# A change to a kernel

A Trainium2 kernel in raw Bass for eight cores. Each change is traced through the code before it is run; then its result is given, and at the end why.

## The inputs

From the reference program:

~~~python
D_MODEL = 2048
BATCH = 4
SEQ = 2048
DEPTH = 1
DEC_BATCH = 128
DEC_SEQ = 4
PAST_LEN = 16384
PAGE_SIZE = 128
CHUNK = 128
HEAD_DIM_A = 128
D_A = D_MODEL
H_A = D_A // HEAD_DIM_A
D_B = D_MODEL
K_CONV = 31
D_FF = 5632
EPS = 1e-6
SPLITS = (D_A, 2 * D_A, 2 * D_A + D_B, 2 * D_A + 2 * D_B, 2 * D_A + 2 * D_B + D_MODEL)
D_IN = 2 * D_A + 2 * D_B + 2 * D_MODEL
kernel_name = "hybrid_gmlp_conformer_conv_decode_step"
def setup_inputs(seed: int = 0) -> dict:
    key = jax.random.key(seed)
    ks = jax.random.split(key, 24)
    f32 = jnp.float32
    def nrm(k, shape, scale):
        return jax.random.normal(k, shape, f32) * scale
    def gain(k, shape):
        return 1.0 + 0.02 * jax.random.normal(k, shape, f32)
    L = DEPTH
    return {
        "x_prompt": nrm(ks[0], (BATCH, SEQ, D_MODEL), 1.0),
        "x_sample": nrm(ks[1], (DEC_BATCH, DEC_SEQ, D_MODEL), 1.0),
        "cache_conv": nrm(ks[2], (L, DEC_BATCH, K_CONV - 1, D_B), 0.5),
        "ffn1_norm": gain(ks[3], (L, D_MODEL)),
        "ffn1_w_gu": nrm(ks[4], (L, D_MODEL, 2 * D_FF), D_MODEL ** -0.5),
        "ffn1_w_down": nrm(ks[5], (L, D_FF, D_MODEL), D_FF ** -0.5),
        "mix_norm": gain(ks[6], (L, D_MODEL)),
        "w_in": nrm(ks[7], (L, D_MODEL, D_IN), D_MODEL ** -0.5),
        "w_s": nrm(ks[8], (L, H_A, CHUNK, CHUNK), CHUNK ** -0.5),
        "b_s": gain(ks[9], (L, H_A, CHUNK)),
        "ln_v_g": gain(ks[10], (L, D_A)),
        "ln_v_b": nrm(ks[11], (L, D_A), 0.02),
        "w_pa": nrm(ks[12], (L, D_A, D_MODEL), D_A ** -0.5),
        "w_dw": nrm(ks[13], (L, K_CONV, D_B), K_CONV ** -0.5),
        "b_dw": nrm(ks[14], (L, D_B), 0.02),
        "ln_c_g": gain(ks[15], (L, D_B)),
        "ln_c_b": nrm(ks[16], (L, D_B), 0.02),
        "w_pb": nrm(ks[17], (L, D_B, D_MODEL), D_B ** -0.5),
        "w_out": nrm(ks[18], (L, D_MODEL, D_MODEL), D_MODEL ** -0.5),
        "ffn2_norm": gain(ks[19], (L, D_MODEL)),
        "ffn2_w_gu": nrm(ks[20], (L, D_MODEL, 2 * D_FF), D_MODEL ** -0.5),
        "ffn2_w_down": nrm(ks[21], (L, D_FF, D_MODEL), D_FF ** -0.5),
        "final_norm": gain(ks[22], (D_MODEL,)),
    }
~~~

## The kernel

This version passes the check below. Parts that the changes do not touch are left out, as marked.

~~~python
import numpy as np
import concourse.bass as bass
import concourse.mybir as mybir
from concourse.bass_utils import run_bass_kernel_spmd
F32 = mybir.dt.float32
BF16 = mybir.dt.bfloat16
AF = mybir.ActivationFunctionType
ALU = mybir.AluOpType
D = 2048
KC = 16
DFF = 5632
NT = 1118
NB = 1088
EPS = 1e-6
ENGS = ["pe", "act", "dve", "pool", "sp"]
SEG_A = [(0, 364), (364, 364), (728, 390)]
SEG_B = [(0, 364), (364, 364), (728, 360)]
XOFF = [0, 23296, 46592]
PV_F1, PV_MIX, PV_F2, PV_FIN, PV_LCG, PV_LCB, PV_LVG, PV_LVB = range(8)
PV_BDW = 8 * 16
NPV = 8 * 16 + 64
NSLOT = 4
SLOT_B = 8192
SKEW = 3
OFF_PV = 0
OFF_ONES = OFF_PV + NPV * 4
OFF_EPS = OFF_ONES + 256
OFF_WST = OFF_EPS + 16
OFF_MS = OFF_WST + 4096
OFF_MSKC = OFF_MS + 2048
OFF_VST = OFF_MSKC + 128
OFF_MV = OFF_VST + 1728
OFF_RS = OFF_MV + 80
OFF_NM = OFF_RS + 48
OFF_SLOTS = 9280
assert OFF_NM + 48 <= OFF_SLOTS
OFF_A = OFF_SLOTS + NSLOT * SLOT_B
OFF_V = OFF_A
OFF_US = OFF_A + 36864
OFF_B = OFF_A + 71680
OFF_T = OFF_B + 71552
T_BYTES = 27520
ARENA_B = OFF_T + T_BYTES
class Plan:
    def __init__(self):
        self.q = {e: [] for e in ENGS}
        self.n = {e: 0 for e in ENGS}
        self.waited = {e: {} for e in ENGS}
        self.dcnt = {}
        self.needed = {e: set() for e in ENGS}
    def wait(self, eng, ev):
        if ev is None:
            return
        k, v = ev
        if self.waited[eng].get(k, 0) >= v:
            return
        self.waited[eng][k] = v
        if k in self.needed:
            self.needed[k].add(v)
        self.q[eng].append(("wait", k, v))
    def op(self, eng, fn, deps=()):
        for d in deps:
            self.wait(eng, d)
        self.n[eng] += 1
        self.q[eng].append(("op", fn, self.n[eng]))
        return (eng, self.n[eng])
    def dma(self, eng, out, in_, semkey, deps=()):
        for d in deps:
            self.wait(eng, d)
        c = self.dcnt.get(semkey, 0) + 16
        self.dcnt[semkey] = c
        self.q[eng].append(("dma", out, in_, semkey))
        return (semkey, c)
    def last(self, eng):
        return (eng, self.n[eng]) if self.n[eng] > 0 else None
class Ring:
    def __init__(self, items):
        self.items = items
        self.i = 0
        self.free = [[] for _ in items]
    def get(self):
        idx = self.i % len(self.items)
        self.i += 1
        return idx, self.items[idx], list(self.free[idx])
    def release(self, idx, events):
        self.free[idx] = [e for e in events if e is not None]
def build_program():
    nc = bass.Bass("TRN2", target_bir_lowering=False)
    def din(name, shape):
        return nc.dram_tensor(name, shape, F32, kind="ExternalInput").ap()
    def dout(name, shape):
        return nc.dram_tensor(name, shape, F32, kind="ExternalOutput").ap()
    xin = [din("xin%d" % s, [128, KC, SEG_A[s][1]]) for s in range(3)]
    cache = din("cache", [16, 30, D])
    cachep = din("cachep", [128, KC, 4, 128])
    pv_d = din("pv", [128, NPV])
    mskc_d = din("mskc", [128, 32])
    wp_d = din("wp", [128, KC, 144])
    maskt_d = din("maskt", [128, 128])
    masks_d = din("masks", [94, 64])
    wst_d = din("wst", [128, 16, 128])
    wcol_d = din("wcol", [94, 16, 4])
    bsr_d = din("bsr", [1, D])
    lnvg_d = din("lnvg", [1, D])
    lnvb_d = din("lnvb", [1, D])
    w_gu1 = din("w_gu1", [44, 128, 4096])
    w_dn1 = din("w_dn1", [32, 128, 2816])
    w_v = din("w_v", [8, 128, 4096])
    w_u = din("w_u", [8, 128, 4096])
# ... lines 110 to 112 left out
    w_out = din("w_out", [8, 128, 4096])
    w_gu2 = din("w_gu2", [44, 128, 4096])
    w_dn2 = din("w_dn2", [32, 128, 2816])
    y_o = dout("y", [128, KC, NB])
    vlast_o = dout("vlast", [128, D])
    vsamp_o = dout("vsamp", [64, D])
    cst_o = dout("cst", [128, KC, 94])
    csso_o = dout("csso", [16, 26, D])
    xsp = [nc.dram_tensor("xsp%d" % s, [128, KC, SEG_A[s][1]], F32, kind="Internal").ap() for s in range(3)]
    gd = nc.dram_tensor("gd", [KC, 128, 4, 280], BF16, kind="Internal").ap()
    cd = nc.dram_tensor("cd", [KC, 128, 4, 272], BF16, kind="Internal").ap()
    P = Plan()
    with nc.sbuf_tensor("arena", [128, ARENA_B // 4], F32) as arena, \
            nc.psum_tensor("ps", [128, 8, 512], F32) as ps:
        def view(off, shape, dt=F32):
            esz = 4 if dt == F32 else 2
            n = int(np.prod(shape))
            a = arena[:, off // 4:(off + n * esz) // 4]
            if dt != F32:
                a = a.bitcast(dt)
            if len(shape) == 2:
                a = a.rearrange("p (a b) -> p a b", a=shape[0])
            elif len(shape) == 3:
                a = a.rearrange("p (a b c) -> p a b c", a=shape[0], b=shape[1])
            return a
        PV = view(OFF_PV, [NPV])
        ONES = view(OFF_ONES, [128], BF16)
        EPSV = view(OFF_EPS, [4])
        WST = view(OFF_WST, [16, 128], BF16)
        MS = view(OFF_MS, [16, 64], BF16)
        MSKC = view(OFF_MSKC, [32])
        VST = view(OFF_VST, [9, 48])
        MV = view(OFF_MV, [9, 2])
        RS = view(OFF_RS, [9])
        NM = view(OFF_NM, [9])
        slots = [view(OFF_SLOTS + i * SLOT_B, [4096], BF16) for i in range(NSLOT)]
        X1 = [view(OFF_A + XOFF[s], [KC, SEG_A[s][1]]) for s in range(3)]
        X2 = [view(OFF_B + XOFF[s], [KC, SEG_B[s][1]]) for s in range(3)]
        H = view(OFF_B, [KC, NT], BF16)
        HID1 = view(OFF_B + 35776, [11, NT], BF16)
        CN = view(OFF_B + 35776, [KC, NB], BF16)
        H2 = view(OFF_US, [KC, NB], BF16)
        HID2 = view(OFF_A, [11, NB], BF16)
        V = view(OFF_V, [9, D], BF16)
        MM_ = view(OFF_V, [KC, NB], BF16)
        US = view(OFF_US, [KC, NB], BF16)
        RSTD = view(OFF_T, [1120])
        SQR = Ring([view(OFF_T + 4480 + i * 784, [392], BF16) for i in range(4)])
        TMPS = Ring([view(OFF_T + 7616 + i * 1568, [392]) for i in range(3)])
        banks = Ring([ps[:, b, :] for b in range(6)])
        stat_banks = Ring([ps[:, b, :] for b in (6, 7)])
        wring = Ring(slots)
        def mm(out, lhsT, rhs, start, stop, deps=()):
            return P.op("pe", lambda e: e.matmul(out, lhsT, rhs, start=start, stop=stop), deps)
        def act(out, in_, func, deps=(), **kw):
            return P.op("act", lambda e: e.activation(out=out, in_=in_, func=func, **kw), deps)
        def tt(out, in0, in1, op, deps=()):
            return P.op("dve", lambda e: e.tensor_tensor(out=out, in0=in0, in1=in1, op=op), deps)
        def ts(out, in0, s1, s2, op0, op1, deps=()):
            return P.op("dve", lambda e: e.tensor_scalar(out=out, in0=in0, scalar1=s1, scalar2=s2,
                                                         op0=op0, op1=op1), deps)
        def stt(out, in0, scalar, in1, op0, op1, deps=()):
            return P.op("dve", lambda e: e.scalar_tensor_tensor(out=out, in0=in0, scalar=scalar, in1=in1,
                                                                op0=op0, op1=op1), deps)
        def recip(out, in_, deps=()):
            return P.op("dve", lambda e: e.reciprocal(out=out, in_=in_), deps)
        def memset(out, val, deps=()):
            return P.op("dve", lambda e: e.memset(out, val), deps)
        def pvc(g, k):
            return PV[:, g * 16 + k:g * 16 + k + 1]
        def wload(src, n, after=()):
            idx, slot, free = wring.get()
            ev = P.dma("pool", slot[:, 0:n], src, "w%d" % idx, deps=free + list(after))
            return idx, slot, ev
        def wk(slot):
            return slot[:, 0:4096].rearrange("p (k n) -> p k n", n=256)
        e_ones = memset(ONES, 1.0)
        e_eps = memset(EPSV, EPS)
        e_mv = memset(MV, 1.0)
        x_ev = {}
        def load_tokens(s):
            for g in range(4):
                x_ev[(s, g)] = P.dma("sp", X1[s][:, 4 * g:4 * g + 4, :], xin[s][:, 4 * g:4 * g + 4, :],
                                     "x%d_%d" % (s, g))
        load_tokens(0)
        ev_pv = P.dma("sp", PV, pv_d, "c_pv")
        load_tokens(1)
        load_tokens(2)
        def rms_steps(gidx, Xs, Hout, segs, s, xdep, out):
            x0, n = segs[s]
            st = {}
            def square(k):
                si, sq, sfree = SQR.get()
                ea = act(sq[:, 0:n], Xs[s][:, k, 0:n], AF.Square, deps=[xdep(s, k)] + sfree)
                st[k] = (si, sq, ea)
            def step(k):
                def run():
                    if k == 0:
                        bi, bk, bfree = stat_banks.get()
                        st["bank"] = (bi, bk)
                        for q in range(3):
                            square(q)
                    else:
                        bfree = []
                    if k + 3 < KC:
                        square(k + 3)
                    si, sq, ea = st[k]
                    bi, bk = st["bank"]
                    lm = mm(bk[:, 0:n], ONES, sq[:, 0:n], k == 0, k == KC - 1, deps=[ea, e_ones] + bfree)
                    SQR.release(si, [lm])
                    st["mm"] = lm
                return run
            def finish():
                bi, bk = st["bank"]
                ea = act(RSTD[:, x0:x0 + n], bk[:, 0:n], AF.Sqrt, deps=[st["mm"], e_eps], bias=EPSV[:, 0:1],
                         scale=1.0 / D)
                stat_banks.release(bi, [ea])
                er = recip(RSTD[:, x0:x0 + n], RSTD[:, x0:x0 + n], deps=[ea])
                for k in range(KC):
                    o = Hout[:, k, x0:x0 + n] if Hout is not None else Xs[s][:, k, 0:n]
                    out[(s, k)] = stt(o, Xs[s][:, k, 0:n], pvc(gidx, k), RSTD[:, x0:x0 + n], ALU.mult, ALU.mult,
                                      deps=[er, ev_pv])
            return [step(k) for k in range(KC)] + [finish]
        def run_steps(steps, n):
            for _ in range(min(n, len(steps))):
                steps.pop(0)()
        def ffn(w_gu, w_dn, segs, Hv, HID, Xs, hready, seg_steps, tail_steps, dn_seg, x_final, hook):
            hid = {}
            hid_free = {0: None, 1: None, 2: None}
            def unit(slot, lev, jj, s, steps):
                x0, n = segs[s]
                W = wk(slot)
                gi_, bg, gfree = banks.get()
                ui_, bu, ufree = banks.get()
                lg = lu = None
                for k in range(KC):
                    lg = mm(bg[:, 0:n], W[:, k, 0:128], Hv[:, k, x0:x0 + n], k == 0, k == KC - 1,
                            deps=[lev, hready[(s, k)]] + (gfree if k == 0 else []))
                ti, tmp, tfree = TMPS.get()
                ea = act(tmp[:, 0:n], bg[:, 0:n], AF.Silu, deps=[lg] + tfree)
                banks.release(gi_, [ea])
                run_steps(steps, 3)
                for k in range(KC):
                    lu = mm(bu[:, 0:n], W[:, k, 128:256], Hv[:, k, x0:x0 + n], k == 0, k == KC - 1,
                            deps=(ufree if k == 0 else []))
                ed = tt(HID[:, jj, x0:x0 + n], tmp[:, 0:n], bu[:, 0:n], ALU.mult, deps=[ea, lu, hid_free[s]])
                banks.release(ui_, [ed])
                TMPS.release(ti, [ed])
                hid[s] = ed
                run_steps(steps, 3)
                return lu
            def down(W, m, mi, s, lev):
                x0, n = segs[s]
                bi, bk, bfree = banks.get()
                ld = None
                for jj in range(11):
                    ld = mm(bk[:, 0:n], W[:, jj, mi * 128:(mi + 1) * 128], HID[:, jj, x0:x0 + n], jj == 0, jj == 10,
                            deps=[lev, hid[s]] + (bfree if jj == 0 else []))
                ed = stt(Xs[s][:, m, 0:n], bk[:, 0:n], 0.5, Xs[s][:, m, 0:n], ALU.mult, ALU.add, deps=[ld])
                banks.release(bi, [ed])
                hid_free[s] = ld
                return ld, ed
            for gi in range(4):
                if gi == 0:
                    held = []
                    for jj in range(SKEW):
                        held.append(wload(w_gu[jj], 4096, after=hook("w", jj)))
                    for s in range(3):
                        for jj in range(SKEW):
                            wi, slot, lev = held[jj]
                            lu = unit(slot, lev, jj, s, seg_steps.get(s + 1, []) if s < 2 else [])
                            if s == 2:
                                wring.release(wi, [lu])
                        if s < 2:
                            run_steps(seg_steps.get(s + 1, []), 99)
                for jj in range(SKEW if gi == 0 else 0, 11):
                    wi, slot, lev = wload(w_gu[gi * 11 + jj], 4096)
                    lu = None
                    for s in range(3):
                        lu = unit(slot, lev, jj, s, [])
                    wring.release(wi, [lu])
                nm = 8 if gi < 3 else 8 - dn_seg
                for mp in range(nm):
                    wi, slot, lev = wload(w_dn[gi * 8 + mp], 2816)
                    W = slot[:, 0:2816].rearrange("p (j n) -> p j n", n=256)
                    ld = None
                    for mi in range(2):
                        for s in range(3):
                            ld, ed = down(W, mp * 2 + mi, mi, s, lev)
                            if gi == 3:
                                x_final[(s, mp * 2 + mi)] = ed
                    wring.release(wi, [ld])
                hook("g", gi)
                if gi == 3:
                    held = []
                    for mp in range(nm, 8):
                        held.append((mp,) + wload(w_dn[gi * 8 + mp], 2816))
                    for s in range(3):
                        for (mp, wi, slot, lev) in held:
                            W = slot[:, 0:2816].rearrange("p (j n) -> p j n", n=256)
                            for mi in range(2):
                                ld, ed = down(W, mp * 2 + mi, mi, s, lev)
                                x_final[(s, mp * 2 + mi)] = ed
                                if s > 0:
                                    run_steps(tail_steps[s - 1], 3)
                            if s == 2:
                                wring.release(wi, [ld])
                        if s > 0:
                            run_steps(tail_steps[s - 1], 99)
                        hook("s", s)
        h1 = {}
        steps1 = {s: rms_steps(PV_F1, X1, H, SEG_A, s, lambda s_, k: x_ev[(s_, k // 4)], h1) for s in range(3)}
        x1f = {}
        hm = {}
        stepsm = {s: rms_steps(PV_MIX, X1, H, SEG_A, s, lambda s_, k: x1f[(s_, k)], hm) for s in range(3)}
        sp_ev = {}
        DN_SEG = 3
        cst = {}
        def hook1(what, i):
            if what == "w":
                return [] if i == 0 else [x_ev[(i - 1, 3)]]
            if what == "g" and i == 0:
                o = OFF_T + 12320
                WSTT = view(o, [16, 128])
                MT = view(o + 8192, [128])
                MSK = view(o + 8704, [64])
                WCOL = view(o + 8960, [16, 4])
                g_ev = P.last("pe")
                c_ev = None
                for dst, src in ((MSKC, mskc_d), (MT, maskt_d), (MSK[0:94], masks_d), (WCOL[0:94], wcol_d),
                                 (WSTT, wst_d)):
                    c_ev = P.dma("sp", dst, src, "c1", deps=[g_ev])
                cst["ev"] = c_ev
                cst["v"] = (WSTT, MT, MSK, WCOL)
                P.dma("sp", csso_o, cache[:, 4:30, :], "o_csso")
            if what == "g" and i == 1:
                WSTT, MT, MSK, WCOL = cst["v"]
                tt(WST, WSTT, MT.unsqueeze(1).to_broadcast([128, 16, 128]), ALU.mult, deps=[cst["ev"]])
                cst["done"] = tt(MS[0:94].rearrange("p h (i s) -> p h i s", s=16),
                                 WCOL[0:94].unsqueeze(3).to_broadcast([94, 16, 4, 16]),
                                 MSK[0:94].rearrange("p (i s) -> p i s", s=16).unsqueeze(1)
                                 .to_broadcast([94, 16, 4, 16]), ALU.mult)
            if what == "g" and i == 3:
                m1 = 16 - 2 * DN_SEG
                for s in range(3):
                    sp_ev[(s, 0)] = P.dma("sp", xsp[s][:, 0:m1, :], X1[s][:, 0:m1, :], "xsa%d" % s,
                                          deps=[x1f[(s, m1 - 1)]])
            if what == "s":
                m1 = 16 - 2 * DN_SEG
                sp_ev[(i, 1)] = P.dma("sp", xsp[i][:, m1:16, :], X1[i][:, m1:16, :], "xsb%d" % i,
                                      deps=[x1f[(i, 15)]])
            return []
        run_steps(steps1[0], 99)
        ffn(w_gu1, w_dn1, SEG_A, H, HID1, X1, h1, {1: steps1[1], 2: steps1[2]}, stepsm, DN_SEG, x1f, hook1)
        o = OFF_US
        WD = []
        for _i in range(2):
            WD.append(view(o, [4, 9, 128], BF16)); o += 9216
        CNPR = Ring([view(o + i * 2176, [4, 272], BF16) for i in range(2)]); o += 4352
        WPR = Ring([view(o + i * 576, [144]) for i in range(3)]); o += 1728
        GS = [view(o + i * 1024, [4, 8, 16], BF16) for i in range(3)]; o += 3072
        GPB = [view(o + i * 2240, [4, 280], BF16) for i in range(2)]; o += 4480
        assert o <= OFF_US + 34816
        TSR = Ring([view(OFF_T + 7616 + i * 1568, [392]) for i in range(3)])
        GP = [view(OFF_T + 12320 + i * 2240, [4, 280], BF16) for i in range(3)]
        GTF = [view(OFF_T + 19040 + i * 376, [94]) for i in range(2)]
        e_gpz = None
        for i in range(3):
            e_gpz = memset(GP[i][:, 0:2, 0:1], 0.0, deps=[cst["done"]])
        gp_free = [[], [], []]
        gtf_free = [[], []]
        gpb_free = [[], []]
        gs_free = [[], [], []]
        wd_free = [[], []]
        gl = {}
        sh = {}
        x1_dead = []
        def glu_unit(c, slot, lev, s, steps):
            x0, n = SEG_A[s]
            W = wk(slot)
            bbi, bb, bbfree = banks.get()
            ai, ba, afree = banks.get()
            lb = la = None
            for k in range(KC):
                lb = mm(bb[:, 0:n], W[:, k, 128:256], H[:, k, x0:x0 + n], k == 0, k == KC - 1,
                        deps=[lev, hm[(s, k)]] + (bbfree if k == 0 else []))
            ti, tsg, tfree = TSR.get()
            ea = act(tsg[:, 0:n], bb[:, 0:n], AF.Sigmoid, deps=[lb] + tfree)
            banks.release(bbi, [ea])
            run_steps(steps, 3)
            for k in range(KC):
                la = mm(ba[:, 0:n], W[:, k, 0:128], H[:, k, x0:x0 + n], k == 0, k == KC - 1,
                        deps=(afree if k == 0 else []))
            G = GP[c % 3]
            np_ = n if s < 2 else 296
            q0 = 8 + x0 // 4
            eg = tt(G[:, :, q0:q0 + np_ // 4].rearrange("p r q -> p q r"),
                    tsg[:, 0:np_].rearrange("p (q r) -> p q r", r=4),
                    ba[:, 0:np_].rearrange("p (q r) -> p q r", r=4), ALU.mult, deps=[ea, la] + gp_free[c % 3])
            if s == 2:
                tt(G[:, :, 264:280], tsg[:, 296:360].rearrange("p (r s) -> p r s", s=16),
                   ba[:, 296:360].rearrange("p (r s) -> p r s", s=16), ALU.mult)
                tt(G[:, 2:4, 0:1], tsg[:, 360:362].rearrange("p (r s) -> p r s", s=1),
                   ba[:, 360:362].rearrange("p (r s) -> p r s", s=1), ALU.mult)
                tt(G[:, :, 1:8].rearrange("p r q -> p q r"), tsg[:, 362:390].rearrange("p (q r) -> p q r", r=4),
                   ba[:, 362:390].rearrange("p (q r) -> p q r", r=4), ALU.mult)
                eg = tt(GTF[c % 2], tsg[:, 266:360], ba[:, 266:360], ALU.mult, deps=gtf_free[c % 2])
                gl[c] = eg
            banks.release(ai, [eg])
            TSR.release(ti, [eg])
            run_steps(steps, 3)
            return la
        def glu_out(c):
            ev = P.dma("sp", gd[c], GP[c % 3], "gw%d" % (c % 3), deps=[gl[c]])
            gp_free[c % 3] = [ev]
            od = P.dma("sp", cst_o[:, c, :], GTF[c % 2], "o_cst%d" % (c % 2))
            gtf_free[c % 2] = [od]
            r = None
            for j in range(4):
                r = P.dma("sp", GPB[c % 2][32 * j:32 * j + 32], gd[c].rearrange("(g c) j n -> j c g n", g=4)[j],
                          "gr%d" % (c % 2), deps=[ev] + gpb_free[c % 2] + x1_dead)
            sh[c] = r
        def conv_weights(c):
            wi, wp, wfree = WPR.get()
            wev = P.dma("sp", wp, wp_d[:, c, :], "wp%d" % wi, deps=wfree + x1_dead)
            e = None
            for h in range(2):
                e = tt(WD[c % 2][:, 2 * h:2 * h + 2].rearrange("p g b (i c) -> p (g b i) c", c=32),
                       MSKC.unsqueeze(1).to_broadcast([128, 72, 32]),
                       wp[:, 72 * h:72 * h + 72].unsqueeze(2).to_broadcast([128, 72, 32]), ALU.mult,
                       deps=[wev] + wd_free[c % 2] + x1_dead)
            WPR.release(wi, [e])
            gsev = P.dma("pool", GS[c % 3], cachep[:, c].rearrange("p g (q s) -> p g q s", s=16), "gs%d" % (c % 3),
                         deps=gs_free[c % 3] + x1_dead)
            return e, gsev
        cw = {}
        cn_ev = {}
        def conv(c):
            e_w, e_gs = cw[c]
            ci, cnp, cfree = CNPR.get()
            ev = ls = None
            Wd, G, S = WD[c % 2], GPB[c % 2], GS[c % 3]
            for g in range(4):
                bi, bk, bfree = banks.get()
                for b in range(9):
                    mm(bk[:, 0:256], Wd[:, g, b, :], G[:, g, b:b + 256], b == 0, b == 8,
                       deps=[e_w, sh[c]] + (bfree if b == 0 else []))
                for b in range(9):
                    rhs = S[:, g, b, :] if b < 8 else G[:, g, 264:280]
                    ls = mm(bk[:, 256:272], Wd[:, g, b, :], rhs, b == 0, b == 8, deps=[e_gs])
                ev = act(cnp[:, g, :], bk[:, 0:272], AF.Identity, deps=[ls] + cfree,
                         bias=PV[:, PV_BDW + 4 * c + g:PV_BDW + 4 * c + g + 1], scale=1.0)
                banks.release(bi, [ev])
            wd_free[c % 2] = [ls]
            gpb_free[c % 2] = [ls]
            gs_free[c % 3] = [ls]
            wv = P.dma("sp", cd[c], cnp, "cw%d" % ci, deps=[ev])
            CNPR.release(ci, [wv])
            r = None
            for g in range(4):
                r = P.dma("sp", CN[32 * g:32 * g + 32, c].rearrange("p (i n) -> p i n", n=272),
                          cd[c].rearrange("(i c) g n -> g c i n", i=4)[g], "cr%d" % (c % 4), deps=[wv])
            cn_ev[c] = r
        held = [wload(w_glu[c], 4096) for c in range(SKEW)]
        for s in range(3):
            for c in range(SKEW):
                wi, slot, lev = held[c]
                la = glu_unit(c, slot, lev, s, stepsm[2])
                if s == 2:
                    wring.release(wi, [la])
                    if c == 0:
                        x1_dead = [hm[(0, 15)], hm[(1, 15)], hm[(2, 15)]] + list(sp_ev.values())
                    cw[c] = conv_weights(c) if c < 2 else None
                    if c < 2:
                        glu_out(c)
            if s == 0:
                run_steps(stepsm[2], 99)
        conv(0)
        cw[2] = conv_weights(2)
        glu_out(2)
        conv(1)
        for c in range(SKEW, KC):
            wi, slot, lev = wload(w_glu[c], 4096)
            cw[c] = conv_weights(c)
            la = None
            for s in range(3):
                la = glu_unit(c, slot, lev, s, [])
            wring.release(wi, [la])
            glu_out(c)
            conv(c - 1)
        conv(KC - 1)
        MEAN = view(OFF_T, [NB])
        RSC = view(OFF_T + 4352, [NB])
        SQC = Ring([view(OFF_T + 8704 + i * 768, [384], BF16) for i in range(6)])
        TBR = Ring([view(OFF_US + i * 4352, [NB]) for i in range(8)])
        TBR.free = [[wd_free[0][0], wd_free[1][0]] + [cn_ev[c] for c in range(KC)] for _ in range(8)]
        BSB = view(OFF_T + 19328, [D])
        bs_ev = P.dma("sp", BSB, bsr_d.to_broadcast([128, D]), "bs", deps=gp_free[0] + gp_free[1] + gp_free[2]
                      + gtf_free[0] + gtf_free[1])
        def rowsum(q):
            def run():
                rbi, rbk, rbfree = banks.get()
                erw = mm(rbk[:, 0:512], ONES, WST[:, 4 * q:4 * q + 4, :].rearrange("p a b -> p (a b)"), True, True,
                         deps=rbfree + [cst["done"]])
                for hh in range(4):
                    h = 4 * q + hh
                    e = stt(BSB[:, h * 128:(h + 1) * 128], rbk[:, hh * 128:(hh + 1) * 128], pvc(PV_LVB, h),
                            BSB[:, h * 128:(h + 1) * 128], ALU.mult, ALU.add, deps=[erw, bs_ev])
                banks.release(rbi, [e])
            return run
        t_dead = [gl[KC - 1], hm[(2, 15)]]
        lnst = {}
        def ln_square(s, k):
            x0, n = SEG_B[s]
            si, sq, sfree = SQC.get()
            ea = act(sq[:, 0:n], CN[:, k, x0:x0 + n], AF.Square, deps=[cn_ev[k]] + t_dead + sfree)
            lnst[(s, k)] = (si, sq, ea)
        def ln_step(s, k):
            def run():
                x0, n = SEG_B[s]
                f1 = f2 = []
                if k == 0:
                    b1, s1, f1 = stat_banks.get()
                    b2, s2, f2 = stat_banks.get()
                    lnst[s] = (b1, s1, b2, s2)
                    for q in range(3):
                        ln_square(s, q)
                if k + 3 < KC:
                    ln_square(s, k + 3)
                b1, s1, b2, s2 = lnst[s]
                si, sq, ea = lnst[(s, k)]
                mm(s1[:, 0:n], ONES, CN[:, k, x0:x0 + n], k == 0, k == KC - 1, deps=[cn_ev[k]] + f1)
                lq = mm(s2[:, 0:n], ONES, sq[:, 0:n], k == 0, k == KC - 1, deps=[ea] + f2)
                SQC.release(si, [lq])
                if k == KC - 1:
                    m_, r_ = MEAN[:, x0:x0 + n], RSC[:, x0:x0 + n]
                    e1 = ts(m_, s1[:, 0:n], 1.0 / D, 0.0, ALU.mult, ALU.add, deps=[lq])
                    stat_banks.release(b1, [e1])
                    e2 = stt(r_, m_, -1.0, m_, ALU.mult, ALU.mult, deps=[e1])
                    e3 = stt(r_, s2[:, 0:n], 1.0 / D, r_, ALU.mult, ALU.add, deps=[e2])
                    stat_banks.release(b2, [e3])
                    lnst["e3"] = e3
            return run
        def ln_root():
            e4 = act(RSC, RSC, AF.Sqrt, deps=[lnst["e3"], e_eps], bias=EPSV[:, 0:1], scale=1.0)
            lnst["e5"] = recip(RSC, RSC, deps=[e4])
        def nothing():
            pass
        pend = []
        cn_fin = {}
        def ln_apply(k):
            def run():
                ti, tb, tfree = TBR.get()
                e6 = tt(tb, CN[:, k, :], MEAN, ALU.subtract, deps=[lnst["e5"]] + tfree)
                e7 = tt(tb, tb, RSC, ALU.mult, deps=[e6])
                pend.append((k, ti, tb, e7))
            return run
        def ln_silu(ks):
            def run():
                for (kk, tj, tbb, e) in [p_ for p_ in pend if p_[0] in ks]:
                    act(CN[:, kk, 0:1024].rearrange("p (q r) -> p r q", r=4),
                        tbb.rearrange("p (r n) -> p r n", n=272)[:, :, 0:256], AF.Silu, deps=[e],
                        scale=pvc(PV_LCG, kk), bias=pvc(PV_LCB, kk))
                    e9 = act(CN[:, kk, 1024:1088].rearrange("p (r s) -> p r s", s=16),
                             tbb.rearrange("p (r n) -> p r n", n=272)[:, :, 256:272], AF.Silu, deps=[e],
                             scale=pvc(PV_LCG, kk), bias=pvc(PV_LCB, kk))
                    TBR.release(tj, [e9])
                    cn_fin[kk] = e9
            return run
# ... lines 582 to 589 left out
        vt = [(t, 128, t * 128) for t in range(8)] + [(8, 94, 1024)]
        v_wait = x1_dead
        st_ev = {}
        v_stats = []
        def v_stat(t, rows, nb, eg):
            e = P.op("dve", lambda e, t=t, rows=rows, nb=nb: e.bn_stats(
                out=VST[0:rows, t, nb * 6:nb * 6 + 6], in_=V[0:rows, t, nb * 256:(nb + 1) * 256]), deps=[eg])
            if nb == 7:
                st_ev[t] = P.op("dve", lambda e, t=t, rows=rows: e.bn_aggr(out=MV[0:rows, t, :],
                                                                           in_=VST[0:rows, t, :]),
                                deps=[e, e_mv])
        for nb in range(8):
            wi, slot, lev = wload(w_v[nb], 4096)
            W = wk(slot)
# ... lines 604 to 629 left out
        VT = [view(OFF_US + 6272 + i * 8192, [D]) for i in range(2)]
        LNG = view(OFF_US + 6272 + 16384, [D])
        LNB = [view(OFF_US + 6272 + 24576, [992]), view(OFF_T + 12800, [1056])]
# ... lines 633 to 642 left out
        def v_out(vtile, rows, out, e_in, key):
            e1 = tt(vtile[0:rows], vtile[0:rows], LNG[0:rows], ALU.mult, deps=[e_in, ln_ev])
            tt(vtile[0:rows, 0:992], vtile[0:rows, 0:992], LNB[0][0:rows], ALU.add, deps=[e1])
            e2 = tt(vtile[0:rows, 992:2048], vtile[0:rows, 992:2048], LNB[1][0:rows], ALU.add, deps=[e1])
            return P.dma("sp", out, vtile[0:rows], key, deps=[e2])
# ... lines 648 to 654 left out
        us_after = []
        def u_unit(c, W, ci, s, lev):
            x0, n = SEG_B[s]
            bi, bk, bfree = banks.get()
            lm = None
            for k in range(KC):
                lm = mm(bk[:, 0:n], W[:, k, ci * 128:(ci + 1) * 128], H[:, k, x0:x0 + n], k == 0, k == KC - 1,
                        deps=[lev] + (bfree if k == 0 else []))
            u_ev[c] = act(U32[c % 2][:, x0:x0 + n], bk[:, 0:n], AF.Gelu_apprx_tanh, deps=[lm] + u_free[c % 2])
            banks.release(bi, [u_ev[c]])
            return lm
# ... lines 666 to 693 left out
        for cp_ in range(8):
            wi, slot, lev = wload(w_u[cp_], 4096)
            W = wk(slot)
# ... lines 697 to 710 left out
        SAR = Ring([view(OFF_T + i * 1472, [364]) for i in range(2)])
        SBR = Ring([view(OFF_T + 2944 + i * 1472, [364]) for i in range(2)])
        TAR = Ring([(view(OFF_T + 5888 + i * 2944, [364]), view(OFF_T + 7360 + i * 2944, [364])) for i in range(2)])
# ... lines 714 to 716 left out
        for c in range(KC):
# ... lines 718 to 721 left out
            for s in range(3):
# ... lines 723 to 751 left out
                m_ev = tt(MM_[:, c, x0:x0 + n], ta[:, 0:n], tb[:, 0:n], ALU.add, deps=[e1, e2])
            wring.release(w2i, [lgb])
            wring.release(w1i, [lya])
        rl = {}
        for mg in range(4):
            for s in range(3):
                rl[(s, mg)] = P.dma("sp", X2[s][:, 4 * mg:4 * mg + 4, :],
                                    xsp[s][:, 4 * mg:4 * mg + 4, 0:SEG_B[s][1]], "xr%d_%d" % (s, mg),
                                    deps=[lya, lyb, lgb, sp_ev[(s, 0)], sp_ev[(s, 1)]])
        x2f = {}
        h2 = {}
        steps2 = {s: rms_steps(PV_F2, X2, H2, SEG_B, s, lambda s_, k: x2f[(s_, k)], h2) for s in range(3)}
        def out_unit(W, mi, m, s, lev):
            x0, n = SEG_B[s]
            bi, bk, bfree = banks.get()
            lm = None
            for k in range(KC):
                lm = mm(bk[:, 0:n], W[:, k, mi * 128:(mi + 1) * 128], MM_[:, k, x0:x0 + n], k == 0, k == KC - 1,
                        deps=[lev, m_ev] + (bfree if k == 0 else []))
            x2f[(s, m)] = tt(X2[s][:, m, :], bk[:, 0:n], X2[s][:, m, :], ALU.add, deps=[lm, rl[(s, m // 4)]])
            banks.release(bi, [x2f[(s, m)]])
            return lm
        OUT_SEG = 3
        for mp in range(8 - OUT_SEG):
            wi, slot, lev = wload(w_out[mp], 4096)
            lm = None
            for mi in range(2):
                for s in range(3):
                    lm = out_unit(wk(slot), mi, mp * 2 + mi, s, lev)
            wring.release(wi, [lm])
        held = [(mp,) + wload(w_out[mp], 4096) for mp in range(8 - OUT_SEG, 8)]
        for s in range(3):
            for (mp, wi, slot, lev) in held:
                for mi in range(2):
                    lm = out_unit(wk(slot), mi, mp * 2 + mi, s, lev)
                    if s > 0:
                        run_steps(steps2[s - 1], 3)
                if s == 2:
                    wring.release(wi, [lm])
            if s > 0:
                run_steps(steps2[s - 1], 99)
        x3f = {}
        yf = {}
        stepsf = {s: rms_steps(PV_FIN, X2, None, SEG_B, s, lambda s_, k: x3f[(s_, k)], yf) for s in range(3)}
        def hook2(what, i):
            return []
        ffn(w_gu2, w_dn2, SEG_B, H2, HID2, X2, h2, {1: steps2[2]}, stepsf, 3, x3f, hook2)
        run_steps(stepsf[2], 99)
        for s in range(3):
            x0, n = SEG_B[s]
            for g in range(4):
                P.dma("sp", y_o[:, 4 * g:4 * g + 4, x0:x0 + n], X2[s][:, 4 * g:4 * g + 4, :], "o_y",
                      deps=[yf[(s, 4 * g + 3)]])
        for ok_ in sorted(k for k in P.dcnt if k.startswith("o_")):
            P.wait("sp", (ok_, P.dcnt[ok_]))
        dkeys = sorted(P.dcnt.keys())
        import contextlib
        with contextlib.ExitStack() as stack:
            esem = {e: stack.enter_context(nc.semaphore("s_" + e)) for e in ("pe", "act", "dve", "pool")}
            dsem = {k: stack.enter_context(nc.semaphore("d_" + k)) for k in dkeys}
            block = stack.enter_context(nc.Block())
            sigval = {}
            for e in ("pe", "act", "dve", "pool"):
                need = sorted(P.needed[e])
                sigval[e] = {idx: i + 1 for i, idx in enumerate(need)}
            def emit(eng, e):
                for item in P.q[eng]:
                    if item[0] == "wait":
                        k, v = item[1], item[2]
                        if k in esem:
                            e.wait_ge(esem[k], sigval[k][v])
                        else:
                            e.wait_ge(dsem[k], v)
                    elif item[0] == "op":
                        ins = item[1](e)
                        idx = item[2]
                        if eng in sigval and idx in sigval[eng]:
                            ins.then_inc(esem[eng], 1)
                    else:
                        ins = e.dma_start(out=item[1], in_=item[2])
                        ins.then_inc(dsem[item[3]], 16)
            @block.tensor
            def _(e):
                emit("pe", e)
            @block.scalar
            def _(e):
                emit("act", e)
            @block.vector
            def _(e):
                emit("dve", e)
            @block.gpsimd
            def _(e):
                emit("pool", e)
            @block.sync
            def _(e):
                emit("sp", e)
    return nc
_CACHE = {}
def _consts():
    jj = np.arange(128)
    maskt = (jj[:, None] <= jj[None, :]).astype(np.float32)
    p = np.arange(64)
    pj, ps_ = p // 16, p % 16
    masks = np.zeros((94, 64), np.float32)
    masks[0:64] = ((ps_[:, None] == ps_[None, :]) & (pj[:, None] <= pj[None, :])).astype(np.float32)
    mskc = np.tile(np.eye(32, dtype=np.float32), (4, 1))
    return maskt, masks, mskc
def _pack_cols(ws, tiles):
    out = np.empty((len(tiles), 128, 4096), np.float32)
    for t, ranges in enumerate(tiles):
        blk = np.concatenate([ws[a][:, c0:c0 + n] for (a, c0, n) in ranges], axis=1)
        out[t] = blk.reshape(16, 128, 256).transpose(1, 0, 2).reshape(128, 4096)
    return out
def _pack_down(w):
    out = np.empty((32, 128, 2816), np.float32)
    for g in range(4):
        for mp in range(8):
            blk = w[g * 1408:(g + 1) * 1408, mp * 256:(mp + 1) * 256]
            out[g * 8 + mp] = blk.reshape(11, 128, 256).transpose(1, 0, 2).reshape(128, 2816)
    return out
def _pack_taps(wd):
    wp = np.zeros((4, 32, KC, 4, 9, 4), np.float32)
    w = wd.reshape(31, KC, 4, 32)
    for j in range(4):
        for b in range(9):
            for i in range(4):
                k = 4 * b + j - i - 2
                if 0 <= k <= 30:
                    wp[j, :, :, :, b, i] = w[k].transpose(2, 0, 1)
    return wp.reshape(128, KC, 144)
def _pack_cache(cc):
    out = np.zeros((4, 32, KC, 4, 8, 16), np.float32)
    c = cc.reshape(16, 30, KC, 4, 32)
    for j in range(4):
        for q in range(8):
            rr = 4 * q + j - 2
            if rr >= 0:
                out[j, :, :, :, q, :] = c[:, rr].transpose(3, 1, 2, 0)
    return out.reshape(128, KC, 4, 128)
def kernel(x_prompt, x_sample, cache_conv, ffn1_norm, ffn1_w_gu, ffn1_w_down, mix_norm,
# ... lines 892 to 894 left out
    A = lambda a: np.ascontiguousarray(np.asarray(a, dtype=f32))
# ... lines 896 to 904 left out
    pv[:, PV_BDW:] = np.tile(A(b_dw[0]).reshape(64, 32).T, (4, 1))
# ... lines 906 to 912 left out
        "wp": _pack_taps(A(w_dw[0])),
# ... lines 914 to 937 left out
        cc = cache_conv[0, c * 16:(c + 1) * 16]
# ... lines 939 to 942 left out
    R = res.results
# ... lines 944 to 964 left out
~~~

## The check

Each version is built for the chip and then run in the instruction-level simulator with its race detector on. The run must end, and the outputs must be finite and agree with the reference within bounds. A version can fail by a data race, a semaphore race, a deadlock, NaN or inf, wrong values, a read of memory that it has not written, or a refusal by the build. The simulator fills memory that was never written with NaN and refuses most reads of bytes that still belong to an earlier tile.

## Change 1, to the kernel above

~~~diff
--- before.py
+++ after.py
@@ -28,7 +28,7 @@
 OFF_WST = OFF_EPS + 16
 OFF_MS = OFF_WST + 4096
 OFF_MSKC = OFF_MS + 2048
-OFF_VST = OFF_MSKC + 128
+OFF_VST = OFF_MSKC + 64
 OFF_MV = OFF_VST + 1728
 OFF_RS = OFF_MV + 80
 OFF_NM = OFF_RS + 48
@@ -140,7 +140,8 @@
         EPSV = view(OFF_EPS, [4])
         WST = view(OFF_WST, [16, 128], BF16)
         MS = view(OFF_MS, [16, 64], BF16)
-        MSKC = view(OFF_MSKC, [32])
+        MSKC = view(OFF_MSKC, [32], BF16)
+        WP = view(OFF_T + 19840, [KC, 144], BF16)
         VST = view(OFF_VST, [9, 48])
         MV = view(OFF_MV, [9, 2])
         RS = view(OFF_RS, [9])
@@ -190,14 +191,12 @@
         e_eps = memset(EPSV, EPS)
         e_mv = memset(MV, 1.0)
         x_ev = {}
-        def load_tokens(s):
+        def load_tokens(s, after=()):
             for g in range(4):
                 x_ev[(s, g)] = P.dma("sp", X1[s][:, 4 * g:4 * g + 4, :], xin[s][:, 4 * g:4 * g + 4, :],
-                                     "x%d_%d" % (s, g))
+                                     "x%d_%d" % (s, g), deps=after)
         load_tokens(0)
         ev_pv = P.dma("sp", PV, pv_d, "c_pv")
-        load_tokens(1)
-        load_tokens(2)
         def rms_steps(gidx, Xs, Hout, segs, s, xdep, out):
             x0, n = segs[s]
             st = {}
@@ -236,7 +235,7 @@
         def run_steps(steps, n):
             for _ in range(min(n, len(steps))):
                 steps.pop(0)()
-        def ffn(w_gu, w_dn, segs, Hv, HID, Xs, hready, seg_steps, tail_steps, dn_seg, x_final, hook):
+        def ffn(w_gu, w_dn, segs, Hv, HID, Xs, hready, seg_steps, tail_steps, dn_seg, x_final, hook, first_order):
             hid = {}
             hid_free = {0: None, 1: None, 2: None}
             def unit(slot, lev, jj, s, steps):
@@ -277,14 +276,17 @@
                     held = []
                     for jj in range(SKEW):
                         held.append(wload(w_gu[jj], 4096, after=hook("w", jj)))
-                    for s in range(3):
-                        for jj in range(SKEW):
-                            wi, slot, lev = held[jj]
-                            lu = unit(slot, lev, jj, s, seg_steps.get(s + 1, []) if s < 2 else [])
-                            if s == 2:
-                                wring.release(wi, [lu])
-                        if s < 2:
-                            run_steps(seg_steps.get(s + 1, []), 99)
+                        hook("wl", jj, held[jj][2])
+                    for (s, jj) in first_order:
+                        wi, slot, lev = held[jj]
+                        if (s, jj) == (1, 0):
+                            run_steps(seg_steps.get(1, []), 99)
+                        if (s, jj) == (2, 0):
+                            run_steps(seg_steps.get(2, []), 99)
+                        nxt = 1 if (s, jj) in first_order[:first_order.index((1, 0))] else 2
+                        lu = unit(slot, lev, jj, s, seg_steps.get(nxt, []) if s < 2 else [])
+                        if s == 2:
+                            wring.release(wi, [lu])
                 for jj in range(SKEW if gi == 0 else 0, 11):
                     wi, slot, lev = wload(w_gu[gi * 11 + jj], 4096)
                     lu = None
@@ -328,9 +330,11 @@
         sp_ev = {}
         DN_SEG = 3
         cst = {}
-        def hook1(what, i):
+        def hook1(what, i, ev=None):
             if what == "w":
                 return [] if i == 0 else [x_ev[(i - 1, 3)]]
+            if what == "wl" and i < 2:
+                load_tokens(i + 1, [ev])
             if what == "g" and i == 0:
                 o = OFF_T + 12320
                 WSTT = view(o, [16, 128])
@@ -339,7 +343,7 @@
                 WCOL = view(o + 8960, [16, 4])
                 g_ev = P.last("pe")
                 c_ev = None
-                for dst, src in ((MSKC, mskc_d), (MT, maskt_d), (MSK[0:94], masks_d), (WCOL[0:94], wcol_d),
+                for dst, src in ((MT, maskt_d), (MSK[0:94], masks_d), (WCOL[0:94], wcol_d),
                                  (WSTT, wst_d)):
                     c_ev = P.dma("sp", dst, src, "c1", deps=[g_ev])
                 cst["ev"] = c_ev
@@ -352,6 +356,9 @@
                                  WCOL[0:94].unsqueeze(3).to_broadcast([94, 16, 4, 16]),
                                  MSK[0:94].rearrange("p (i s) -> p i s", s=16).unsqueeze(1)
                                  .to_broadcast([94, 16, 4, 16]), ALU.mult)
+            if what == "g" and i == 2:
+                P.dma("pool", MSKC, mskc_d, "c_wp", deps=[cst["done"]])
+                cst["wp"] = P.dma("pool", WP, wp_d, "c_wp")
             if what == "g" and i == 3:
                 m1 = 16 - 2 * DN_SEG
                 for s in range(3):
@@ -363,15 +370,15 @@
                                       deps=[x1f[(i, 15)]])
             return []
         run_steps(steps1[0], 99)
-        ffn(w_gu1, w_dn1, SEG_A, H, HID1, X1, h1, {1: steps1[1], 2: steps1[2]}, stepsm, DN_SEG, x1f, hook1)
+        ffn(w_gu1, w_dn1, SEG_A, H, HID1, X1, h1, {1: steps1[1], 2: steps1[2]}, stepsm, DN_SEG, x1f, hook1,
+            [(0, 0), (0, 1), (1, 0), (1, 1), (0, 2), (1, 2), (2, 0), (2, 1), (2, 2)])
         o = OFF_US
         WD = []
         for _i in range(2):
             WD.append(view(o, [4, 9, 128], BF16)); o += 9216
         CNPR = Ring([view(o + i * 2176, [4, 272], BF16) for i in range(2)]); o += 4352
-        WPR = Ring([view(o + i * 576, [144]) for i in range(3)]); o += 1728
         GS = [view(o + i * 1024, [4, 8, 16], BF16) for i in range(3)]; o += 3072
-        GPB = [view(o + i * 2240, [4, 280], BF16) for i in range(2)]; o += 4480
+        GPB = [view(o + i * 2240, [4, 280], BF16) for i in range(3)]; o += 6720
         assert o <= OFF_US + 34816
         TSR = Ring([view(OFF_T + 7616 + i * 1568, [392]) for i in range(3)])
         GP = [view(OFF_T + 12320 + i * 2240, [4, 280], BF16) for i in range(3)]
@@ -381,11 +388,13 @@
             e_gpz = memset(GP[i][:, 0:2, 0:1], 0.0, deps=[cst["done"]])
         gp_free = [[], [], []]
         gtf_free = [[], []]
-        gpb_free = [[], []]
+        gpb_free = [[], [], []]
         gs_free = [[], [], []]
         wd_free = [[], []]
         gl = {}
         sh = {}
+        gw = {}
+        cn_ev = {}
         x1_dead = []
         def glu_unit(c, slot, lev, s, steps):
             x0, n = SEG_A[s]
@@ -427,31 +436,35 @@
             gp_free[c % 3] = [ev]
             od = P.dma("sp", cst_o[:, c, :], GTF[c % 2], "o_cst%d" % (c % 2))
             gtf_free[c % 2] = [od]
+            gw[c] = ev
+        def glu_in():
+            c = len(sh)
+            if c not in gw or (c >= 3 and c - 3 not in cn_ev):
+                return
             r = None
             for j in range(4):
-                r = P.dma("sp", GPB[c % 2][32 * j:32 * j + 32], gd[c].rearrange("(g c) j n -> j c g n", g=4)[j],
-                          "gr%d" % (c % 2), deps=[ev] + gpb_free[c % 2] + x1_dead)
+                r = P.dma("sp", GPB[c % 3][32 * j:32 * j + 32], gd[c].rearrange("(g c) j n -> j c g n", g=4)[j],
+                          "gr%d" % (c % 3), deps=[gw[c]] + gpb_free[c % 3] + x1_dead)
             sh[c] = r
         def conv_weights(c):
-            wi, wp, wfree = WPR.get()
-            wev = P.dma("sp", wp, wp_d[:, c, :], "wp%d" % wi, deps=wfree + x1_dead)
+            wp = WP[:, c]
             e = None
             for h in range(2):
                 e = tt(WD[c % 2][:, 2 * h:2 * h + 2].rearrange("p g b (i c) -> p (g b i) c", c=32),
                        MSKC.unsqueeze(1).to_broadcast([128, 72, 32]),
                        wp[:, 72 * h:72 * h + 72].unsqueeze(2).to_broadcast([128, 72, 32]), ALU.mult,
-                       deps=[wev] + wd_free[c % 2] + x1_dead)
-            WPR.release(wi, [e])
-            gsev = P.dma("pool", GS[c % 3], cachep[:, c].rearrange("p g (q s) -> p g q s", s=16), "gs%d" % (c % 3),
+                       deps=[cst["wp"]] + wd_free[c % 2] + x1_dead)
+            return e
+        def conv_cache(c):
+            return P.dma("pool", GS[c % 3], cachep[:, c].rearrange("p g (q s) -> p g q s", s=16), "gs%d" % (c % 3),
                          deps=gs_free[c % 3] + x1_dead)
-            return e, gsev
+        cg = {}
         cw = {}
-        cn_ev = {}
         def conv(c):
-            e_w, e_gs = cw[c]
+            e_w, e_gs = cw[c], cg[c]
             ci, cnp, cfree = CNPR.get()
             ev = ls = None
-            Wd, G, S = WD[c % 2], GPB[c % 2], GS[c % 3]
+            Wd, G, S = WD[c % 2], GPB[c % 3], GS[c % 3]
             for g in range(4):
                 bi, bk, bfree = banks.get()
                 for b in range(9):
@@ -464,7 +477,7 @@
                          bias=PV[:, PV_BDW + 4 * c + g:PV_BDW + 4 * c + g + 1], scale=1.0)
                 banks.release(bi, [ev])
             wd_free[c % 2] = [ls]
-            gpb_free[c % 2] = [ls]
+            gpb_free[c % 3] = [ls]
             gs_free[c % 3] = [ls]
             wv = P.dma("sp", cd[c], cnp, "cw%d" % ci, deps=[ev])
             CNPR.release(ci, [wv])
@@ -482,24 +495,30 @@
                     wring.release(wi, [la])
                     if c == 0:
                         x1_dead = [hm[(0, 15)], hm[(1, 15)], hm[(2, 15)]] + list(sp_ev.values())
-                    cw[c] = conv_weights(c) if c < 2 else None
-                    if c < 2:
-                        glu_out(c)
+                    glu_out(c)
+                    glu_in()
             if s == 0:
                 run_steps(stepsm[2], 99)
-        conv(0)
-        cw[2] = conv_weights(2)
-        glu_out(2)
-        conv(1)
+        for c in range(3):
+            cg[c] = conv_cache(c)
+        cw[0] = conv_weights(0)
+        cw[1] = conv_weights(1)
+        order = {3: [0], 4: [1, 2], 5: [3, 4]}
         for c in range(SKEW, KC):
             wi, slot, lev = wload(w_glu[c], 4096)
-            cw[c] = conv_weights(c)
             la = None
             for s in range(3):
                 la = glu_unit(c, slot, lev, s, [])
             wring.release(wi, [la])
             glu_out(c)
-            conv(c - 1)
+            glu_in()
+            for cc in order.get(c, [c - 1]):
+                conv(cc)
+                glu_in()
+                if cc + 2 < KC:
+                    cw[cc + 2] = conv_weights(cc + 2)
+                if cc + 3 < KC:
+                    cg[cc + 3] = conv_cache(cc + 3)
         conv(KC - 1)
         MEAN = view(OFF_T, [NB])
         RSC = view(OFF_T + 4352, [NB])
@@ -508,7 +527,7 @@
         TBR.free = [[wd_free[0][0], wd_free[1][0]] + [cn_ev[c] for c in range(KC)] for _ in range(8)]
         BSB = view(OFF_T + 19328, [D])
         bs_ev = P.dma("sp", BSB, bsr_d.to_broadcast([128, D]), "bs", deps=gp_free[0] + gp_free[1] + gp_free[2]
-                      + gtf_free[0] + gtf_free[1])
+                      + gtf_free[0] + gtf_free[1] + [cw[KC - 1]])
         def rowsum(q):
             def run():
                 rbi, rbk, rbfree = banks.get()
@@ -793,9 +812,10 @@
         x3f = {}
         yf = {}
         stepsf = {s: rms_steps(PV_FIN, X2, None, SEG_B, s, lambda s_, k: x3f[(s_, k)], yf) for s in range(3)}
-        def hook2(what, i):
+        def hook2(what, i, ev=None):
             return []
-        ffn(w_gu2, w_dn2, SEG_B, H2, HID2, X2, h2, {1: steps2[2]}, stepsf, 3, x3f, hook2)
+        ffn(w_gu2, w_dn2, SEG_B, H2, HID2, X2, h2, {1: steps2[2]}, stepsf, 3, x3f, hook2,
+            [(s, jj) for s in range(3) for jj in range(SKEW)])
         run_steps(stepsf[2], 99)
         for s in range(3):
             x0, n = SEG_B[s]
~~~

### Trace

**Step 1: the hunks in order.**
- `OFF_VST = OFF_MSKC + 64` moves VST, MV, RS and NM down by 64 bytes.
- MSKC becomes bf16, and the new `WP` is [16, 144] bf16 at OFF_T+19840.
- `load_tokens(s, after)` runs for s = 1, 2 from the new hook `"wl"`, on semaphores x1_*, x2_*.
- `ffn` takes `first_order`, which reorders the first nine units and the rms steps between them.
- The hook at `"g", 0` no longer loads MSKC. The hook at `"g", 2` loads MSKC and WP from the pool queue on `c_wp`.
- WPR goes. GPB becomes three buffers with semaphores gr0..gr2.
- `glu_out` is split into `glu_out` and `glu_in`, and `conv_weights` into `conv_weights` and `conv_cache`.
- The conv loop gets `order`. `bs_ev` gains `cw[KC - 1]`. `hook2` and the second `ffn` call follow the new signature.

**Step 2: constant region.** PV ends at 768, ONES at 1024, EPS at 1040, WST at 5136, MS at 7184. MSKC takes 32*2 = 64 bytes, to 7248. VST ends at 8976, MV at 9056, RS at 9104, NM within 9152, under 9280. All starts are multiples of 4. The build assertion holds.

**Step 3: does WP share bytes with anything live?** WP covers OFF_T+19840 to +24448. GTF ends at 19040+752 = 19792, GP at 19040, TMPS/TSR at 12320, so these are disjoint. The constants staged by the `"g", 0` hook do overlap: WSTT runs to 20512, MT to 21024, MSK to 21280, WCOL to 21536. Their readers are the two `tt` calls in the `"g", 1` hook. The load carries `deps=[cst["done"]]`, the second of them, and the Trainium skill's PSUM page calls the VectorE queue strict FIFO, so the first has finished too. Both waited for `cst["ev"]`, so the c1 writes have landed. Four c1 DMAs instead of five give 64, and `P.dma` counts that itself.

After conv, BSB covers OFF_T+19328 to +27520 and would overwrite WP. `bs_ev` now waits on `cw[KC - 1]`, the last DVE read of WP. Closed by that line.

**Step 4: first reads of MSKC and WP.** Both DMAs go to the pool queue with f32 source and bf16 destination; the Trainium skill's DMA page allows a cast only from GpSimd. They share `c_wp`. The only wait is at 32, the full count of both, so a mixture of partial increments cannot satisfy it early. `conv_weights` carries `deps=[cst["wp"]]`. The second DMA has no dependencies of its own but follows the pool wait in program order. The `tt` takes bf16 broadcasts [128, 72, 32] to a bf16 output. The mask is 0 or 1, so rounding before the product gives the same values as rounding after.

**Step 5: token loads.** SP: x0, pv, wait w0 ≥ 16, x1, wait w1 ≥ 16, x2. Pool: w0; wait x_ev(0,3), w1; wait x_ev(1,3), w2. `hook("w", 2)` reads x_ev[(1, 3)], which `hook("wl", 0)` has already created. The chain x0 → w1 → x2 and w0 → x1 → w2 has no cycle. Can SP's wait on w0 meet a later refill? Slot 0 is refilled after unit (2, 0), which needs x2, issued by SP after that wait. The same argument covers w1.

**Step 6: `first_order` in FFN1.** Index of (1, 0) is 2. Units (0,0) and (0,1) run 12 of the 17 steps for segment 1, and the rest run before (1,0). Units (1,0), (1,1), (0,2), (1,2) offer 24 slots for segment 2's 17 steps. Segment 1's steps end before segment 2's begin, so SQR and the statistics banks are not interleaved. Every `hready[(s, k)]` exists on use. Slots are released at (2, jj), the last user. In FFN2 the index is 3, `seg_steps` has only key 1, and its rest runs before (1,0), as before.

**Step 7: the conv space.** Two WD take 18432, CNPR 4352, GS 3072, GPB 6720: 32576, under 34816. All overlie X1. WD, GS and GPB writes carry `x1_dead`, assigned at c == 0 before the first `glu_in`. CNPR's writer, the ACT copy, follows matmuls that waited for `e_w`. The new third GPB buffer is covered by the same dependency.

**Step 8: `glu_in` and `order` by hand.** The first segment loop emits gw[0..2] and sh[0..2].
- c=3: gw[3]; `glu_in` wants cn_ev[0] and returns; conv(0); sh[3] into GPB[0] after conv(0)'s `ls`; cw[2], cg[3].
- c=4: gw[4]; conv(1), sh[4], cw[3], cg[4]; conv(2), where gw[5] is absent; cw[4], cg[5].
- c=5: gw[5], sh[5] after conv(2); conv(3), cw[5], cg[6]; conv(4), cw[6], cg[7].
- c=6: sh[6] after conv(3); conv(5). A middle trip, c=10: sh[10] after conv(7), conv(9), cw[11], cg[12].
- c=15: sh[15] after conv(12); conv(14). Then conv(15), with cw[15] from conv(13) and cg[15] from conv(12).

No key is missing. cw[cc+2] reuses WD[cc%2] after `wd_free` from conv(cc); cg[cc+3] reuses GS[cc%3] likewise.

**Step 9: semaphores gw, gr, gs.** Could `glu_out(c+3)` be issued before SP waits for gw[c]? In the trips of step 8, sh[c] always follows gw[c] within the same iteration, so no. Each gr semaphore's next group of four waits for the conv that consumed the previous full 64. Each gs refill waits likewise. GTF[0] for c=2 waits for `o_cst0` of c=0.

**Step 10: `cr%d`.** conv(c) and conv(c+4) share a semaphore with no completion wait between them on the printed lines. conv(0) and conv(4) are still separated by other convs, and the change alters neither key nor wait. The lines 582 to 589 that drive the LN steps are left out. The four-conv spacing and final totals (256 per key) remain as they were, leaving a small residual doubt about timing only.

**Step 11: the LN phase.** SQC slots reach OFF_T+13312, into GP[0], last read by gw[15]. ACT reaches that write after conv(15)'s activation, whose matmuls waited for sh[15], itself after gw[15]. TBR overlies WD, CNPR, GS and GPB. `TBR.free` holds both last `ls` values and all cn_ev, which covers the third GPB buffer too, since PE reads it before `ls`.

**Step 12: cycles overall.** Every dependency passed to `P.op` or `P.dma` is an event already emitted, so waits point backwards in one total order and cannot close a loop. `hook2` accepts the third argument.

**Step 13: weighing.** No fault was found. The riskiest new access is the long-lived WP, lying over the staged constants and under BSB; `deps=[cst["done"]]` and `+ [cw[KC - 1]]` close both ends. The forecast is a pass, with the doubt of step 10 remaining.

Verdict before the run: it passes the check (chance of passing: 89 in 100).

### Result

The version passed the check.

## Why change 1 passed

A near version failed with a data race:

~~~text
RaceCondition: Single-core race (core 0)
WRITE(arena) without proper synchronization with prior op READ(arena) which is PE instruction #6817, but this WRITE is only synchronized with PE instructions through #6816. The current op is SDMA packets on HWDGE queue of SP (qSPDynamicHW) engines 0,1,2,3,4,5,6,7,8,9,10,11,12,13,14,15 (#44 on engine 0).
Prior Instruction I-7585 :  PE Matmult out=[dt.float32@ps_set:[[4096, 128], [1, 256]]] in=[dt.bfloat16@arena_set+52384:[[106400, 128], [1, 256]], dt.bfloat16@arena_set+39456:[[106400, 128], [1, 128]]] start_tensor_calc=True stop_tensor_calc=False tile_size=(128, 128) tile_position=(0, 0) 
[cut]
~~~

From that version to this one:

~~~diff
--- before.py
+++ after.py
@@ -394,4 +394,6 @@
         gl = {}
         sh = {}
+        gw = {}
+        cn_ev = {}
         x1_dead = []
         def glu_unit(c, slot, lev, s, steps):
@@ -435,8 +437,13 @@
             od = P.dma("sp", cst_o[:, c, :], GTF[c % 2], "o_cst%d" % (c % 2))
             gtf_free[c % 2] = [od]
+            gw[c] = ev
+        def glu_in():
+            c = len(sh)
+            if c not in gw or (c >= 3 and c - 3 not in cn_ev):
+                return
             r = None
             for j in range(4):
                 r = P.dma("sp", GPB[c % 3][32 * j:32 * j + 32], gd[c].rearrange("(g c) j n -> j c g n", g=4)[j],
-                          "gr%d" % (c % 3), deps=[ev] + gpb_free[c % 3] + x1_dead)
+                          "gr%d" % (c % 3), deps=[gw[c]] + gpb_free[c % 3] + x1_dead)
             sh[c] = r
         def conv_weights(c):
@@ -454,5 +461,4 @@
         cg = {}
         cw = {}
-        cn_ev = {}
         def conv(c):
             e_w, e_gs = cw[c], cg[c]
@@ -491,4 +497,5 @@
                         x1_dead = [hm[(0, 15)], hm[(1, 15)], hm[(2, 15)]] + list(sp_ev.values())
                     glu_out(c)
+                    glu_in()
             if s == 0:
                 run_steps(stepsm[2], 99)
@@ -505,6 +512,8 @@
             wring.release(wi, [la])
             glu_out(c)
+            glu_in()
             for cc in order.get(c, [c - 1]):
                 conv(cc)
+                glu_in()
                 if cc + 2 < KC:
                     cw[cc + 2] = conv_weights(cc + 2)
~~~

The easiest place to break is the refill of `GPB[c % 3]`. `deps=[gw[c]] + gpb_free[c % 3] + x1_dead` is evaluated when the DMA is emitted, so `gpb_free` must already hold the `ls` of the conv that reads the old contents. Since `order = {3: [0], 4: [1, 2], 5: [3, 4]}` runs convs late, `glu_out(3)` precedes `conv(0)`. The guard `c >= 3 and c - 3 not in cn_ev` makes `glu_in` return there, and the call after `conv(cc)` emits the load with `gpb_free[0] = [ls]`.

The near version emitted the load inside `glu_out`. For c = 3 `gpb_free[0]` was still empty and SP knew PE only through the last GLU matmul. The message fits: bf16 offset 52384 is byte 104768, `GPB[0]`, and 39456 is byte 78912, `WD[0]` at g = 0, b = 0. With width 256 and `start_tensor_calc=True`, #6817 is likely the first matmul of `conv(0)`, and #6816 the last of the GLU unit. By the code, c = 4 had the same gap (not run past the first error); from c = 5 the matching conv was already emitted, since trip 4 emits `conv(2)`.

The rule comes from the code and the message: a wait covers only events recorded before the DMA is emitted. The earlier kernel called `conv(c - 1)` each trip, so `gpb_free[c % 2]` already held the `ls` of conv(c - 2).

The trace in hindsight. The forecast was right. Step 8 decided it: it ran `glu_in` by hand, saw c=3 return because cn_ev[0] was missing, and placed sh[3] "into GPB[0] after conv(0)'s `ls`". Step 9 then tied each gr group to the consuming conv. Step 10 noted that lines 582 to 589 are left out and kept a doubt over the `cr%d` keys, whose key and waits this change leaves alone. The pass settles that doubt only for the check, not for a chip. The near version's fault is exactly the order that step 8 traced.

To carry over. When convs are delayed against the loads that feed them in a kernel whose free lists are read at emission, check for each early trip that the last reader of the reused buffer was emitted, and its event stored, before the refill is emitted.
